# A change to a kernel

A Trainium2 kernel in Tile. Each change is traced through the code before it is run; then its result is given, and at the end why.

## The inputs

From the reference program:

~~~python
D_MODEL = 1024
BATCH = 1
SEQ = 256
DEPTH = 2
CTX_LEN = 256
GRID_W = 64
HEAD_DIM = 64
N_HEADS = 8
N_KV_HEADS = 2
GQA = N_HEADS // N_KV_HEADS
ATTN_WIDTH = N_HEADS * HEAD_DIM
KV_WIDTH = N_KV_HEADS * HEAD_DIM
WINDOW = 128
ATTN_BLOCK = 128
ATTN_SCALE = HEAD_DIM ** -0.5
ROPE_BASE = 10000.0
CONV_WIDTH = D_MODEL // 4
GM_WIDTH = D_MODEL // 4
GM_GROUPS = 4
GM_HEAD = GM_WIDTH // GM_GROUPS
CHUNK = 128
MIX_WIDTH = ATTN_WIDTH + CONV_WIDTH + GM_WIDTH
IN_WIDTH = ATTN_WIDTH + 2 * KV_WIDTH + 3 * CONV_WIDTH + 2 * GM_WIDTH
SPLIT_POINTS = (ATTN_WIDTH,
                ATTN_WIDTH + KV_WIDTH,
                ATTN_WIDTH + 2 * KV_WIDTH,
                ATTN_WIDTH + 2 * KV_WIDTH + CONV_WIDTH,
                ATTN_WIDTH + 2 * KV_WIDTH + 2 * CONV_WIDTH,
                ATTN_WIDTH + 2 * KV_WIDTH + 3 * CONV_WIDTH,
                ATTN_WIDTH + 2 * KV_WIDTH + 3 * CONV_WIDTH + GM_WIDTH)
N_GROUPS = 4
EXP_PER_GROUP = 8
TOP_K = 2
MOE_BLOCK = 128
def setup_inputs(seed=0):
    out = dict(first_inputs(seed))
    for name, value in second_inputs(seed + 1).items():
        if name != "x":
            out[name + "_2"] = value
    return out
def setup_inputs(seed=0):
    import zlib
    import numpy as np
    out = dict(_drawn_inputs(seed))
    spreads = {}
    factors = {'attn_sink': 8.0,
     'gm_bs': 5.396,
     'b_rg': 6.98,
     'b_re': 3.906,
     'swa_sinks_2': 8.0,
     'ssm_norm_w_2': 3.565,
     'norm_xq_w_2': 8.0,
     'norm_mem_w_2': 8.0}
    for name, (base, spread) in spreads.items():
        noise = np.random.default_rng([zlib.crc32(name.encode()), seed]).standard_normal(out[name].shape)
        drawn = base * np.exp(spread * noise) if base else spread * noise
        out[name] = __import__('jax').numpy.asarray(drawn.astype(out[name].dtype))
    for name, factor in factors.items():
        out[name] = (out[name] * factor).astype(out[name].dtype)
    return out
~~~

## The kernel

This version passes the check below. Parts that the changes do not touch are left out, as marked.

~~~python
import math
from collections import deque
from contextlib import ExitStack
import numpy as np
import concourse.bass as bass
import concourse.tile as tile
from concourse import mybir
from concourse.bass import ds
import concourse._compat as _compat
def _warn_once_fixed(msg, *args, **kwargs):
    pass
_compat.warn_once_per_call_stack = _warn_once_fixed
# ... lines 13 to 15 left out
BF = mybir.dt.bfloat16
# ... lines 17 to 20 left out
PSUM = bass.MemoryType.PSUM
DRAM = bass.MemoryType.DRAM
P = 128
D = 1024
KD = 8
S = 256
# ... lines 27 to 30 left out
NE = 32
# ... lines 32 to 36 left out
def make_plan(caps, order):
    lists = {"b": [], "m": [], "s": []}
    p = 0
    while p < len(caps):
# ... lines 41 to 44 left out
        else:
            n = P // c
            assert caps[p:p + n] == [c] * n
            lists["m" if c == 64 else "s"].append((c, list(range(p, p + n)), 0))
            p += n
    groups, blocks, stages = [], [], []
    for i, pat in enumerate(order):
        ids = list(range(len(groups), len(groups) + len(pat)))
        groups += [lists[ch].pop(0) for ch in pat]
        blocks.append(ids)
# ... lines 55 to 61 left out
def constants():
# ... lines 63 to 97 left out
    row, colp = (t // 64).astype(f), (t % 64).astype(f)
    ang = np.zeros((P, S), f)
    for d in range(P):
        pos = row if d % 64 < 32 else colp
# ... lines 102 to 111 left out
class Stream:
# ... lines 113 to 144 left out
    def push_kn(self, src, ks, n, level=0, queue=None):
        per = self.UNIT // n
        for k0 in range(0, ks, per):
            kk = min(per, ks - k0)
            def fn(t, k0=k0, kk=kk):
                with queue or ExitStack():
                    i = (self.nc.gpsimd if queue else self.nc.sync).dma_start(
                        t[:, :kk * n].rearrange("p (k f) -> p k f", k=kk),
                        src[k0 * P:(k0 + kk) * P].rearrange("(k p) f -> p k f", p=P)).ins
# ... lines 154 to 156 left out
    def push_ex(self, src, reg, k0, per, n):
        def fn(t):
            r = reg()
            self.last = self.nc.sync.dma_start(
                t[:, :per * n].rearrange("p (k f) -> p k f", k=per),
                src[ds(r, 1), k0 * P:(k0 + per) * P, :].rearrange("o (k p) f -> p (o k) f", p=P)).ins
        self.push(fn, 2)
    def get_kn(self, ks, n):
        per = self.UNIT // n
        units, views = [], []
        for k0 in range(0, ks, per):
            u = self.get()
            units.append(u)
            for k in range(min(per, ks - k0)):
                views.append(u[0][:, k * n:(k + 1) * n])
        return views, units
class Pair:
    def __init__(self, hi, lo):
        self.hi, self.lo = hi, lo
    def __getitem__(self, ix):
        return Pair(self.hi[ix], self.lo[ix])
class Kern:
# ... lines 179 to 189 left out
    def ev(self, out, in_, scale=None, bias=None, eng=None):
        nc = self.nc
        n = in_.free_size()
        if eng is None:
            eng = "act" if self.ld["act"] <= self.ld["dve"] else "dve"
        self.ld[eng] += n + 150
        if eng == "act":
            if scale is None and bias is None:
                nc.scalar.copy(out, in_)
            else:
                nc.scalar.activation(out, in_, AF.Identity, scale=1.0 if scale is None else scale,
                                     bias=0.0 if bias is None else bias)
        else:
            if scale is None and bias is None:
                nc.vector.tensor_copy(out, in_)
            elif bias is None:
                nc.vector.tensor_scalar(out, in_, scale, None, op0=OP.mult)
            else:
                nc.vector.tensor_scalar(out, in_, scale, bias, op0=OP.mult, op1=OP.add)
    def pt(self, tag="mm", shape=None, dt=F32):
        return self.ps.tile(shape or [P, 512], dt, name=self.nm("ps" + tag), tag=tag,
                            bufs={"mm": 4, "t": 2, "s": 2}[tag])
    def mm(self, out, lhsT, rhs, start, stop):
        return self.nc.tensor.matmul(out, lhsT, rhs, start=start, stop=stop).ins
# ... lines 214 to 220 stand in the diff
        if hi_eng == "act":
            self.nc.scalar.copy(out.hi, src)
        else:
            self.nc.vector.tensor_copy(out.hi, src)
        e = self.nc.vector if eng == "dve" else self.nc.gpsimd
        e.tensor_tensor(out.lo, src, out.hi.bitcast(F32), op=OP.subtract)
# ... lines 227 to 229 left out
    def get_split(self, n=256):
        ws = self.ws
        u = ws.get()
        if self.wsp:
            p = self.pair(self.wsp, [P, ws.UNIT], "wsplit", bufs=2)
        else:
            p = Pair(*(self.wb.tile([P, ws.UNIT], F32R, name=self.nm("wsplit"), tag=f"ws1_{self.wbi + z}", bufs=1)
                       for z in range(2)))
            self.wbi = 2 - self.wbi
        self.split(p, u[0], eng="dve")
        ws.done([u])
        return [p[:, k * n:(k + 1) * n] for k in range(ws.UNIT // n)]
# ... lines 242 to 244 left out
    def setup(self, es):
        nc, tc = self.nc, self.tc
        a = self.a
        cp = es.enter_context(tc.tile_pool(name="const", bufs=1))
# ... lines 249 to 270 left out
        self.identb = cp.tile([P, P], BF, name="identb")
        nc.vector.tensor_copy(self.identb, self.ident)
        self.mask = cp.tile([P, 3, P], BF, name="maskb")
# ... lines 274 to 287 left out
        ps = self.pt("s")
# ... lines 289 to 292 left out
    def ln_stats(self, pool, x):
# ... lines 294 to 297 left out
        mv = pool.tile([P, 2], F32, name=self.nm("bnmv"), tag="bnmv", bufs=4)
# ... lines 299 to 314 left out
        ps = self.pt("s")
# ... lines 316 to 318 left out
    def push_cols(self, w, c0, c1, level=0):
        for c in range(c0, c1, 256):
            self.ws.push_kn(w[:, c:c + 256], KD, 256, level)
# ... lines 322 to 331 left out
    def ada_chunk(self, l, n, pool):
        nc = self.nc
        ps = self.pt("mm")
# ... lines 335 to 340 left out
        self.ev(part, ps)
# ... lines 342 to 347 left out
    def bcast(self, pool, outs, cols):
        nc = self.nc
        n = len(outs)
        ps = self.pt("s")
        self.tr(ps[:8 * n, :P], cols)
# ... lines 353 to 356 left out
        for i, o in enumerate(outs):
            self.bc_last = nc.gpsimd.dma_start(o, row_b(d[8 * i:8 * i + 8, :], D)).ins
    def transposed_mod(self, pool, out, xs, A, B, c):
        nc = self.nc
        for k in range(0, KD, 2):
# ... lines 362 to 366 left out
            for kk in range(2):
                self.ev(x[:, kk, :], ps[:, kk * S:(kk + 1) * S], scale=A[:, k + kk, c:c + 1],
                        bias=B[:, k + kk, c:c + 1], eng="dve" if kk else "act")
            self.split(out[:, k:k + 2, c * S:(c + 1) * S], x)
    def raw_T(self, raw, xs, c):
        for k in range(0, KD, 2):
# ... lines 373 to 376 left out
            self.ev(raw[:, k:k + 2, c * S:(c + 1) * S], ps.rearrange("p (k t) -> p k t", k=2))
    def apply_mod(self, out, raw, A, B, k):
        for c in range(2):
            x = raw[:, k, c * S:(c + 1) * S]
            self.ev(x, x, scale=A[:, k, c:c + 1], bias=B[:, k, c:c + 1], eng="dve" if c else "act")
            self.split(out[:, k, c * S:(c + 1) * S], x, eng="pool" if k % 2 and not c else "dve")
    def fm(self, w, j, hT, n0, n1):
        ps = self.pt("mm")
        for k in range(KD):
            self.mm3(ps[:, :n1 - n0], w[k][:, j * P:(j + 1) * P], hT[:, k, n0:n1], k == 0, k == KD - 1)
        return ps[:, :n1 - n0]
# ... lines 388 to 394 stand in the diff
        t = pool.tile([P, S], F32, name=self.nm("ropet"), tag="ropet", bufs=2)
        nc.scalar.copy(t, ps)
        pr = self.pt("t")
        self.mm(pr[:, :S], R, t, True, True)
# ... lines 399 to 403 left out
    def softmax_pair(self, pool, sps, nk, scale, sink, P_out):
        nc = self.nc
        nh = len(sps)
        sm = lambda s: pool.tile([P, nh], F32, name=self.nm(s), tag=s, bufs=3)
        mx = sm("mx")
        for i, s in enumerate(sps):
            nc.vector.reduce_max(mx[:, i:i + 1], s[:, :nk], axis=AX.X)
        nm = sm("nm")
        if sink is not None:
            m = sm("m")
            nc.vector.scalar_tensor_tensor(m, mx, scale, sink, op0=OP.mult, op1=OP.max)
# ... lines 415 to 418 left out
        elif isinstance(scale, tuple):
            nc.vector.tensor_tensor(nm, mx, scale[1], op=OP.mult)
        else:
            nc.vector.tensor_scalar(nm, mx, -scale, None, op0=OP.mult)
        den = sm("den")
        for i, s in enumerate(sps):
            sc = scale[0][:, i:i + 1] if isinstance(scale, tuple) else scale
            nc.scalar.activation(P_out[i], s[:, :nk], AF.Exp, scale=sc, bias=nm[:, i:i + 1],
                                 accum_out=den[:, i:i + 1])
        rd = sm("rd")
        if sink is not None:
            nc.vector.tensor_tensor(den, den, es, op=OP.add)
        nc.vector.reciprocal(rd, den)
        for i in range(nh):
            nc.vector.tensor_scalar(P_out[i], P_out[i], rd[:, i:i + 1], None, op0=OP.mult)
    def gqa_attention(self, pool, qT, kdup, v, q0, keys, masks, sinkB, scale, out, gate=None):
        nc = self.nc
        nk = len(keys)
        assert keys == list(range(keys[0], keys[0] + nk))
# ... lines 438 to 457 stand in the diff
                for g0 in range(0, nk, 2):
                    g1 = min(nk, g0 + 2)
                    tp = self.pt("t")
                    for i in range(g0, g1):
                        for par in range(2):
                            o = ((i - g0) * 2 + par) * P
                            self.tr(tp[:, o:o + P], Pt[:, par, i * P:(i + 1) * P])
                    self.ev(PT[:, g0:g1, :, cc, :],
                            tp[:, :(g1 - g0) * 2 * P].rearrange("p (i r q) -> p i r q", r=2, q=P))
            for i, kt in enumerate(keys):
                for par in range(2):
                    b = 64 * par
                    self.mm(pov[b:b + 64, 2 * kv:2 * kv + 2, :], v[:, kt, 64 * kv:64 * kv + 64],
                            PT[:, i, par, :, :], i == 0, i == nk - 1)
        if gate is None:
            self.ev(out, pov)
        else:
            o = pool.tile([P, 4, P], F32, name=self.nm("ogate"), tag="ogate", bufs=1)
            nc.vector.tensor_tensor(o, pov, gate, op=OP.mult)
            self.split(out, o, eng="pool")
    def block1_layer(self, l, acc, hT, fill, after):
# ... lines 479 to 481 left out
        N = NT * P
        es = ExitStack()
        e2 = ExitStack()
        mp = e2.enter_context(tc.tile_pool(name=f"mix{l}", bufs=1))
        mixT = mp.tile([P, KD, N], F32, name=f"mixT{l}")
# ... lines 487 to 495 left out
        self.dense_in(l, last, NT, hT, fill, mixT)
# ... lines 497 to 502 left out
        if last:
            self.km = self.s2_es.enter_context(self.rpool("km"))
            mT = self.km.tile([P, KD, S], F32, name="memT", tag="K1", bufs=1)
# ... lines 506 to 513 left out
        tok = self.pair(es.enter_context(self.rpool(f"tokp{l}")), [P, NT, D], f"tok{l}")
        G2 = lp.tile([P, 1 if last else 2, D], F32, name=f"G2_{l}")
# ... lines 516 to 530 left out
    def dense_in(self, l, last, NT, hT, fill, mixT):
        nc, tc, a = self.nc, self.tc, self.a
        N = NT * P
        pq = nc.scalar if last else nc.sync
        with ExitStack() as es:
            dp = es.enter_context(self.rpool(f"din{l}"))
            c1 = dp.tile([P, 896], F32, name=f"c1_{l}")
# ... lines 538 to 546 left out
            get_split = lambda: pre.pop(0) if pre else self.get_split()
            sinkB = dp.tile([P, 8], F32, name=f"sinkB{l}")
            pq.dma_start(sinkB, row_b(a["attn_sink"][l], 8))
            with self.rpool(f"att{l}") as ap_:
                qT = dp.tile([P, 4, N], F32, name=f"qT{l}")
                kT = dp.tile([P, 512], F32, name=f"kT{l}")
# ... lines 553 to 636 left out
                for t in range(NT):
                    bs = dp.tile([P, 6], F32, name=self.nm("gbs"), tag="gbs", bufs=2)
                    nc.vector.bn_stats(bs, gv[:, t, :])
                    mv = dp.tile([P, 2], F32, name=self.nm("gmv"), tag="gmv", bufs=2)
# ... lines 641 to 672 left out
    def dense_out(self, l, last, NT, acc, mixT, wr, br, lgc, lbc, logits, tok, G2, mid):
# ... lines 674 to 677 left out
        with tc.tile_pool(name=f"dout{l}", bufs=1) as dp:
# ... lines 679 to 685 left out
            cols = dp.tile([P, 3, nw, KD], F32, name=f"rowc{l}")
# ... lines 687 to 763 left out
    def dense_out_tail(self, l, t, dp, acc, st, A, B, lin, lg, lb, pl, logits, tok, end):
        nc = self.nc
        z = acc[t]
        mv = dp.tile([P, 2], F32, name=self.nm("bnmv"), tag="bnmv", bufs=4)
# ... lines 768 to 774 left out
        nc.scalar.activation(z, z, AF.Identity, scale=rs, bias=nb)
# ... lines 776 to 784 left out
    def route(self, pool, lg, NT, M, gate):
# ... lines 786 to 810 left out
        m1, _, oh1 = first_max(el, self.w8, 8)
# ... lines 812 to 819 left out
        def gates():
# ... lines 821 to 839 left out
    def plan(self, pool, rp, NT, M, gate):
        nc = self.nc
        N = NT * P
# ... lines 843 to 885 left out
        pos = pool.tile([P, NT, NE], F32, name=self.nm("pos"))
# ... lines 887 to 940 left out
    def moe(self, l, NT, lp, tok, logits, acc, G2):
        nc, tc, a = self.nc, self.tc, self.a
        groups, blocks, stages = self.plans[NT]
        with (self.rpool if NT == 2 else lambda n: tc.tile_pool(name=n, bufs=1))(f"rt{l}") as rp:
            M = rp.tile([P, NT, NE], F32, name=f"M{l}")
            gate = rp.tile([P, NT, NE], F32, name=f"gate{l}")
            for ll, n in self.ADA_RT[l]:
                self.ada_chunk(ll, n, rp)
            gates = self.route(rp, logits, NT, M, gate)
# ... lines 950 to 961 left out
        if l:
            self.k0 = self.km.tile([P, KD, S], F32, name="mkT0", tag="K0", bufs=1)
# ... lines 964 to 981 left out
    def moe_main(self, l, NT, pl, tok, acc, G2):
        nc, tc = self.nc, self.tc
        N = NT * P
        groups, blocks, stages = self.plans[NT]
        who = (0, 0, 1, 1)[:NT]
        with tc.tile_pool(name=f"moeb{l}", bufs=1) as mp, tc.tile_pool(name=f"moe{l}", bufs=1) as mp0:
            T = lambda shape, tag, bufs, dt=F32: (mp0 if tag in ("xT", "G", "gcol") else mp).tile(
                shape, dt, name=self.nm(tag), tag=tag, bufs=bufs)
            def prep(b):
# ... lines 991 to 1014 left out
                def gates():
# ... lines 1016 to 1067 left out
            for si, (b, z, g) in enumerate(stages):
# ... lines 1069 to 1113 left out
                if not any(zz == "B" and bb == b for bb, zz, _ in stages[si:]) and b + 1 < len(blocks):
                    if not any(zz == "C" and bb == b and not any(z3 == "B" and b3 == b for b3, z3, _ in stages[x:])
                               for x, (bb, zz, _) in enumerate(stages[:si])):
                        nxt = prep(b + 1)
# ... lines 1118 to 1143 left out
    def fallback(self, l, NT, pl, tok, acc, G2, T):
# ... lines 1145 to 1147 left out
        with tc.If(fv > 0):
# ... lines 1149 to 1152 left out
            nc.vector.tensor_tensor(ov, pl["pos"], self.cap[NT][:, None, :].to_broadcast([P, NT, NE]), op=OP.is_ge)
# ... lines 1154 to 1164 left out
            with tc.For_i(0, NE, 1) as e:
# ... lines 1166 to 1169 left out
                def product(src, k, c, lhs, ps, first, last):
                    w = T([P, 512], "hT", 2)
                    nc.sync.dma_start(w, a[src][l][ds(e, 1), k * P:(k + 1) * P, c].rearrange("o p f -> p (o f)"))
                    for t in range(NT):
                        tp = self.pt("t")
                        self.tr(tp[:, 0:P], lhs(t))
                        xT = T([P, 512], "yh0", 1)[:, 0:P]
# ... lines 1177 to 1204 left out
    def ln_z(self, pool, r):
        rs, nb = self.ln_stats(pool, r)
        self.nc.scalar.activation(r, r, AF.Identity, scale=rs, bias=nb)
    def ln2(self, l, acc):
        nc, tc, a = self.nc, self.tc, self.a
        with tc.tile_pool(name=f"ln2_{l}", bufs=1) as dp:
            lg = dp.tile([P, D], F32, name=f"lng2_{l}")
            nc.scalar.dma_start(lg, row_b(a["ln2_g"][l], D))
            lb = dp.tile([P, D], F32, name=f"lnb2_{l}")
            nc.scalar.dma_start(lb, row_b(a["ln2_b"][l], D))
# ... lines 1215 to 1222 left out
    def rms_recip(self, pool, ss):
# ... lines 1224 to 1229 left out
        nc.scalar.activation(sd, ss, AF.Sqrt, bias=self.epsc, scale=1.0 / D)
# ... lines 1231 to 1233 left out
    def norm_T(self, hT, xs, ssq, wcol):
        nc = self.nc
        with self.rpool(self.nm("ntmp")) as tp:
            dg = []
            for t in range(2):
# ... lines 1239 to 1241 left out
                dg.append(d)
            for k in range(0, KD, 2):
                self.scaled_T(hT, xs, wcol, k, lambda o, i, t: self.mm(o, i, dg[t], True, True))
    def scaled_T(self, hT, xs, wcol, k, tr):
        nc = self.nc
        ps = self.pt("t")
# ... lines 1248 to 1250 left out
        for kk in range(2):
            o, p_ = hT[:, k + kk, :], ps[:, kk * S:(kk + 1) * S]
            w = wcol[:, k + kk:k + kk + 1]
            if not isinstance(o, Pair):
                nc.scalar.activation(o, p_, AF.Copy, scale=w)
                continue
            nc.scalar.activation(o.hi, p_, AF.Copy, scale=w)
            nc.vector.scalar_tensor_tensor(o.lo, p_, w, o.hi.bitcast(F32), op0=OP.mult, op1=OP.subtract)
    def push_block2(self, l):
        a = self.a
        w = a["w_in_2"][l]
        cols = lambda n, l: self.push_cols(a[n][l], 0, D)
        if l == 0:
            cols("w_mv_2", 0)
        self.push_cols(w, 0, 2816)
# ... lines 1266 to 1277 stand in the diff
            xp = pool or es.enter_context(self.rpool(f"memx{l}"))
            xs, ssq = [], []
            if pool:
                m = self.km.tile([P, 2, D], F32, name="memx0", tag="K0", bufs=1)
                nc.scalar.dma_start(m, a["mem_2"][0].rearrange("(t p) d -> p t d", p=P))
                xs = [m[:, t, :] for t in range(2)]
            else:
                with self.tc.issue_after(self.ws.last):
                    for t in range(2):
                        x = xp.tile([P, D], F32, name=self.nm("memx"))
                        nc.sync.dma_start(x, a["mem_2"][0, t * P:(t + 1) * P, :])
                        xs.append(x)
            for x in xs:
# ... lines 1291 to 1293 left out
                ssq.append(q)
            self.norm_T(mT, xs, ssq, self.prm[l]["nmw"] if wcol is None else wcol)
    def mem_k0(self, mT, mkT, us):
        for u in us:
            w, units = self.k0w[u]
            with self.tc.issue_after(self.pe_marks[u]) if u in [0, 1] else ExitStack():
                for j in range(2):
# ... lines 1301 to 1303 left out
                    self.ev(mkT[:, 2 * u + j, :], ps[:, :S], eng="act")
            self.ws.done(units)
    def mem_v0(self, mT, mv):
        for u in range(4):
            w, units = self.ws.get_kn(KD, 256)
            for t in range(2):
                ps = self.pt("mm")
                for k in range(KD):
# ... lines 1312 to 1324 stand in the diff
    def log1p_exp_neg_abs(self, pool, x, shape):
        nc = self.nc
        T = lambda n: pool.tile(shape, F32, name=self.nm(n), tag=n, bufs=1)
        e, w, ln, mk = T("lpe"), T("lpw"), T("lpl"), T("lpm")
        nc.vector.scalar_tensor_tensor(e, x, -1.0, x, op0=OP.mult, op1=OP.max)
        nc.scalar.activation(e, e, AF.Exp, scale=-1.0)
# ... lines 1331 to 1340 left out
    def params2_load(self, sp):
        nc, a = self.nc, self.a
        self.small = deque()
        load = lambda o, i: self.small.append(lambda: nc.sync.dma_start(o, i))
        self.c2 = sp.tile([P, 896], F32, name="c2")
        load(self.c2, a["cst_2"])
        self.prm = []
        for l in range(2):
            r = {}
            rows = r["rows"] = sp.tile([P, P], F32, name=f"rows{l}", tag=f"rows{l}", bufs=1)
# ... lines 1351 to 1359 left out
            def rowb(n, k):
                t = sp.tile([P, k], F32, name=self.nm(n))
                load(t, row_b(a[n][l], k))
                return t
            r["sinkB"] = rowb("swa_sinks_2", 8)
            dtb = r["dtb"] = sp.tile([P, 24], F32, name=f"dtb{l}")
# ... lines 1366 to 1368 left out
            dsk = r["dsk"] = sp.tile([P, 8], F32, name=f"dsk{l}")
            for par in range(2):
                src = a["d_skip_2"][l]
                load(dsk[64 * par:64 * par + 64, :],
                     bass.AP(tensor=src.tensor, offset=src.offset + par, ap=[[0, 64], [2, 8]]))
            self.prm.append(r)
    def params2(self, sp):
        nc, a = self.nc, self.a
        c2 = self.c2
        trif = sp.tile([P, S], F32, name="trif")
        nc.vector.tensor_copy(trif, self.tri[:, 0:S])
        sel3 = sp.tile([P, 24], BF, name="sel3")
        nc.vector.tensor_scalar(sel3, self.iota[:, 0:24], self.rcol[:, 2:3], None, op0=OP.is_equal)
        rsc = sp.tile([P, 1], F32, name="rsc")
        nc.vector.tensor_scalar(rsc, self.rcol[:, 2:3], 7.5, -9.0, op0=OP.is_lt, op1=OP.mult)
        nc.vector.tensor_scalar(rsc, rsc, 1.0, None, op0=OP.add)
        for l, r in enumerate(self.prm):
# ... lines 1386 to 1390 left out
            cols = sp.tile([P, n], F32, name=f"prm{l}")
# ... lines 1392 to 1405 left out
    def gates2(self, l, hT, dp):
        nc, r = self.nc, self.prm[l]
        fd = dp.tile([P, 2, 24], F32, name=f"fd{l}")
        ps = self.pt("s")
# ... lines 1410 to 1412 left out
        self.ev(fdT, ps[0:32, 0:S])
        ps = self.pt("s")
# ... lines 1415 to 1430 left out
        ps = self.pt("s")
# ... lines 1432 to 1436 left out
        dst = dp.tile([P, 16], F32, name=f"dst{l}")
        nc.vector.tensor_tensor(dst, ps[:, 32:48], nacs[:, 0, :], op=OP.add)
        nc.scalar.activation(dst, dst, AF.Exp)
        ps = self.pt("s")
        row = lambda i: L[:, i].rearrange("p r c -> p (r c)")
# ... lines 1442 to 1446 left out
        c3 = dp.tile([96, S], BF, name=f"c3{l}")
        nc.vector.tensor_copy(c3, x)
        part = dp.tile([96, S], BF, name=f"c3p{l}")
        nc.vector.tensor_tensor(x, x, c3, op=OP.subtract)
        nc.vector.tensor_copy(part, x)
        nc.gpsimd.tensor_copy(c3[32:64], part[32:64])
        nc.vector.tensor_tensor(x, x, part, op=OP.subtract)
        nc.gpsimd.tensor_copy(c3[64:96], x[64:96])
        return dt, nacs, dst, c3
    def row_of(self, l, h, n=P):
        return self.prm[l]["sel3"][0:96, h:h + 1].to_broadcast([96, n])
    def block2_layer(self, l, xs, ssq, start):
        nc, tc = self.nc, self.tc
        r = self.prm[l]
        with ExitStack() as es:
            ma = es.enter_context(self.rpool(f"b2m{l}"))
            mixA = self.pair(ma, [P, 8, S], f"mixA{l}")
            with ExitStack() as e2:
                dp = e2.enter_context(self.rpool(f"b2d{l}"))
                eh, e3 = ExitStack(), ExitStack()
                hT = self.pair(eh.enter_context(self.rpool(f"b2h{l}")), [P, KD, S], "h2T")
                self.norm_T(hT, xs, [q[:, 0:1] for q in ssq] if start else ssq, r["wmix"])
                if start:
                    start()
                gates = self.gates2(l, hT, dp)
                fx = eh.enter_context(self.rpool(f"fox{l}"))
                with tc.tile_pool(name=f"swa{l}", bufs=1) as sp:
                    sw = self.swa_proj(l, hT, sp)
                    self.swa_attention(sw, sp, r["sinkB"], mixA)
                    fo = self.fox_proj(l, hT, fx)
                sp = e3.enter_context(tc.tile_pool(name=f"ssm{l}", bufs=1))
                self.fox_attention(l, fo, gates[3], fx, mixA)
                zg, xT = self.ssm_proj(l, hT, sp)
                eh.close()
                rb = dp.tile([P, 2], F32, name=f"rb{l}")
                self.ssm(l, zg, xT, gates, e2, e3, xs, mixA, rb)
                e3.close()
                em = ExitStack()
                mp = em.enter_context(tc.tile_pool(name=f"ma{l}", bufs=1))
                hT = self.pair(mp, [P, KD, S], "hqT")
                dp = e2.enter_context(self.rpool(f"b2o{l}"))
                for u in range(4):
                    w = self.get_split()
                    for t in range(2):
                        ps = self.tm(w, self.mixB, t, 0, 256)
# ... lines 1492 to 1497 left out
    def swa_proj(self, l, hT, dp):
        nc, r = self.nc, self.prm[l]
        R, C, Sn = r["R"], r["C"], r["Sn"]
        qT = dp.tile([P, 4, S], F32, name=f"sqT{l}")
        kd = dp.tile([P, 2, S], F32, name=f"skd{l}")
        v = dp.tile([P, 2, P], F32, name=f"sv{l}")
        sg = dp.tile([P, 4, S], F32, name=f"sg{l}")
        for u in range(2):
            w = self.get_split()
            for j in range(2):
                self.rope(dp, qT[:, 2 * u + j, :], self.fm(w, j, hT, 0, S), R, C, Sn)
        kT = dp.tile([P, S], F32, name=f"skT{l}")
        w = self.get_split()
        self.rope(dp, kT, self.fm(w, 0, hT, 0, S), R, C, Sn)
        for q in range(2):
            ps = self.pt("t")
            self.mm(ps[:, :S], r["dup"][q], kT, True, True)
            self.ev(kd[:, q, :], ps[:, :S])
        vT = dp.tile([P, S], F32, name=f"svT{l}")
        self.ev(vT, self.fm(w, 1, hT, 0, S))
        ps = self.pt("t")
        for t in range(2):
            self.tr(ps[:, t * P:(t + 1) * P], vT[:, t * P:(t + 1) * P])
        self.ev(v.rearrange("p t f -> p (t f)"), ps[:, :S])
        for u in range(2):
            w = self.get_split()
            for j in range(2):
                nc.scalar.activation(sg[:, 2 * u + j, :], self.fm(w, j, hT, 0, S), AF.Silu)
        return qT, kd, v, sg
    def swa_attention(self, sw, dp, sinkB, mixT):
        qT, kd, v, sg = sw
        for qb in range(2):
            self.gqa_attention(dp, qT, kd, v, qb * P, [0] if qb == 0 else [0, 1],
                               {0: 0} if qb == 0 else {0: 2, 1: 0}, sinkB, 64 ** -0.5,
                               mixT[:, 0:4, qb * P:(qb + 1) * P], gate=sg[:, :, qb * P:(qb + 1) * P])
    def fox_proj(self, l, hT, dp):
        nc = self.nc
        qk = self.km.tile([P, KD, S], F32, name=f"fqk{l}", tag="K0" if l else "K1", bufs=1)
        qT, kT = qk[:, 0:4, :], qk[:, 4:8, :]
        v = dp.tile([P, 2, 512], F32, name=f"fv{l}")
        sg = dp.tile([P, 4, S], F32, name=f"fg{l}")
        for dstT in (qT, kT):
            for u in range(2):
                w = self.get_split()
                for j in range(2):
                    self.ev(dstT[:, 2 * u + j, :], self.fm(w, j, hT, 0, S))
        for u in range(2):
            w = self.get_split()
            for t in range(2):
                self.ev(v[:, t, u * 256:(u + 1) * 256], self.tm(w, hT, t, 0, 256))
        for u in range(2):
            w = self.get_split()
            for j in range(2):
                nc.scalar.activation(sg[:, 2 * u + j, :], self.fm(w, j, hT, 0, S), AF.Silu)
        return qT, kT, v, sg
    def fox_attention(self, l, fo, c3, dp, mixT):
        nc = self.nc
        qT, kT, v, sg = fo
        sc = 64 ** -0.5
        for qb in range(2):
# ... lines 1558 to 1573 stand in the diff
                for i in range(nk):
                    for par in range(2):
                        self.tr(tp[:, (i * 2 + par) * P:(i * 2 + par + 1) * P], Pt[:, par, i * P:(i + 1) * P])
                PT = dp.tile([P, nk, 2, P], F32, name=self.nm("fPT"), tag="fPT", bufs=2)
                self.ev(PT.rearrange("p i r q -> p (i r q)"), tp[:, :nk * 2 * P])
                for i in range(nk):
                    for par in range(2):
                        self.mm(pov[64 * par:64 * par + 64, c, :], v[:, i, (2 * c + par) * 64:(2 * c + par + 1) * 64],
                                PT[:, i, par, :], i == 0, i == nk - 1)
            o = dp.tile([P, 4, P], F32, name=self.nm("fo"), tag="fo", bufs=1)
            nc.vector.tensor_tensor(o, pov, sg[:, :, qb * P:(qb + 1) * P], op=OP.mult)
            self.split(mixT[:, 4:8, qb * P:(qb + 1) * P], o, eng="pool")
    def ssm_proj(self, l, hT, dp):
        nc, r = self.nc, self.prm[l]
        cw, cbias = r["cw"], r["cbias"]
        zg = dp.tile([P, 8, S], F32, name=f"zg{l}")
        for u in range(4):
            w = self.get_split()
            for j in range(2):
                nc.scalar.activation(zg[:, 2 * u + j, :], self.fm(w, j, hT, 0, S), AF.Silu)
        xT = dp.tile([P, 12, S], F32, name=f"xT{l}")
        for u in range(6):
            w = self.get_split()
            for j in range(2):
                i = 2 * u + j
                ps = self.fm(w, j, hT, 0, S)
                x = dp.tile([P, S + 3], F32, name=self.nm("cvu"), tag="cvu", bufs=2)
                nc.gpsimd.memset(x[:, 0:3], 0.0)
                nc.scalar.copy(x[:, 3:S + 3], ps)
                y = dp.tile([P, S], F32, name=self.nm("cvy"), tag="cvy", bufs=2)
                nc.scalar.activation(y, ps, AF.Identity, scale=cw[:, 36 + i:37 + i], bias=cbias[:, i:i + 1])
                for tap in range(3):
                    nc.vector.scalar_tensor_tensor(y, x[:, tap:tap + S], cw[:, 12 * tap + i:12 * tap + i + 1], y,
                                                   op0=OP.mult, op1=OP.add)
                nc.scalar.activation(xT[:, i, :], y, AF.Silu)
        return zg, xT
    def ssm(self, l, zg, xT, gates, es, e3, xs, mixA, rb):
        nc, r = self.nc, self.prm[l]
        dt, nacs, dst, c3 = gates
        dsk, wssm = r["dsk"], r["wssm"]
        mixB = self.mixB = self.pair(es.enter_context(self.rpool(f"mixB{l}")), [P, 8, S], f"mixB{l}")
        dp = e3.enter_context(self.rpool(f"ssc{l}"))
        xd = dp.tile([P, 2, D], F32, name=f"xd{l}")
        for t in range(2):
            for h in range(2):
                ps = self.pt("t")
                for k in range(4):
                    self.tr(ps[:, k * P:(k + 1) * P], xT[:, 4 * h + k, t * P:(t + 1) * P])
# ... lines 1622 to 1625 left out
        ps = self.pt("t")
        for g in range(2):
            self.tr(ps[:, g * P:(g + 1) * P], xT[:, 8 + g, 0:P])
        bt = dp.tile([P, 2, P], F32, name=f"bt{l}")
        self.ev(bt.rearrange("p g n -> p (g n)"), ps[:, :2 * P])
        xd2 = []
        for g in range(2):
            x = dp.tile([P, 8, 64], F32, name=self.nm("xd2"), tag="dM", bufs=3)
            nc.gpsimd.tensor_tensor(x, xd[:, 0, g * 512:(g + 1) * 512].rearrange("p (h d) -> p h d", h=8),
                                    dst[:, 8 * g:8 * g + 8][:, :, None].to_broadcast([P, 8, 64]), op=OP.mult)
            xd2.append(x)
        cbT = dp.tile([P, 2, 2, P], F32, name=f"cbT{l}")
        ps = self.pt("t")
        for t in range(2):
            for g in range(2):
                o = (2 * t + g) * P
                self.mm(ps[:, o:o + P], xT[:, 8 + g, t * P:(t + 1) * P], xT[:, 10 + g, t * P:(t + 1) * P], True, True)
        self.ev(cbT.rearrange("p t g l -> p (t g l)"), ps)
        stt = dp.tile([P, 2, 512], F32, name=f"state{l}")
        for g in range(2):
            ps = self.pt("mm")
            self.mm(ps, bt[:, g, :], xd2[g].rearrange("p h d -> p (h d)"), True, True)
            self.ev(stt[:, g, :], ps)
        pss = self.pt("s")
        def decay(c):
            g = c // 4
            pd = self.pt("mm")
            for par in range(2):
                o = par * S
                self.mm(pd[:, o:o + S], self.row_of(l, 8 + 2 * c + par), c3, True, False)
                for t in range(2):
                    self.mm(pd[:, o + t * P:o + (t + 1) * P], self.identb, self.mask[:, 1, :], False, t == 1)
            M = dp.tile([P, 2, 2, P], F32, name=self.nm("dM"), tag="dM", bufs=3)
            for par in range(2):
                for t in range(2):
                    h = 2 * c + par
                    nc.scalar.activation(M[:, par, t, :], pd[:, (2 * par + t) * P:(2 * par + t + 1) * P], AF.Exp,
# ... lines 1663 to 1665 left out
        nxt = decay(0)
        for c in range(8):
            g = c // 4
            M, nxt = nxt, decay(c + 1) if c < 7 else None
            if c % 2 == 0:
                w = self.get_split()
            py = self.pt("mm")
            for t in range(2):
                for par in range(2):
                    h = 2 * c + par
                    self.mm(py[64 * par:64 * par + 64, t * P:(t + 1) * P], xd[:, t, h * 64:(h + 1) * 64],
                            M[:, par, t, :], True, True)
            pe = self.pt("t")
            for par in range(2):
                self.mm(pe[64 * par:64 * par + 64, 0:P], self.row_of(l, 8 + 2 * c + par, 64), c3[:, P:S], True, True)
            self.mm(pe[:, P:2 * P], stt[:, g, (c % 4) * P:(c % 4 + 1) * P], xT[:, 10 + g, P:S], True, True)
# ... lines 1682 to 1685 left out
            nc.vector.scalar_tensor_tensor(y, xT[:, c, :], dsk[:, c:c + 1], py[:, 0:S], op0=OP.mult, op1=OP.add)
            nc.vector.tensor_tensor(y[:, P:S], y[:, P:S], E, op=OP.add)
            o = zg[:, c, :]
            nc.gpsimd.tensor_tensor(o, o, y, op=OP.mult)
            m = mixB[:, c, :]
            nc.scalar.activation(m.hi, o, AF.Copy, scale=wssm[:, c:c + 1])
            nc.vector.scalar_tensor_tensor(m.lo, o, wssm[:, c:c + 1], m.hi.bitcast(F32), op0=OP.mult, op1=OP.subtract)
# ... lines 1693 to 1697 left out
            ps = self.tm(w, mixA, t, 0, 256)
            o = xs[t][:, u * 256:(u + 1) * 256]
            nc.vector.tensor_tensor(o, o, ps, op=OP.add)
        for t in range(2):
            nc.vector.reduce_sum(rb[:, t:t + 1], pss[:, 8 * t:8 * t + 8], axis=AX.X)
        nc.scalar.activation(rb, rb, AF.Sqrt, scale=1.0 / 1024, bias=self.epsc)
        nc.vector.reciprocal(rb, rb)
    def mem_attention(self, l, xs, ssq, dp, hT):
# ... lines 1706 to 1718 stand in the diff
            nc.vector.tensor_scalar(sc[1], sc[0], -1.0, None, op0=OP.mult)
            qT = dp.tile([P, KD, S], F32, name=f"mqT{l}")
            for u in range(4):
                w = self.get_split()
# ... lines 1723 to 1735 stand in the diff
                for m in range(2):
                    for qb in range(2):
                        self.tr(tp[:, m * S + qb * P:m * S + (qb + 1) * P], Pt[:, qb, m * P:(m + 1) * P])
                PT = dp.tile([P, 2, S], F32, name=self.nm("mPT"), tag="mPT", bufs=2)
                self.ev(PT.rearrange("p m q -> p (m q)"), tp)
                po = self.pt("s")
                for d in range(2):
                    for m in range(2):
                        self.mm(po[:, d * S:(d + 1) * S], mv[:, m, h * S + d * P:h * S + (d + 1) * P], PT[:, m, :],
                                m == 0, m == 1)
# ... lines 1746 to 1753 stand in the diff
                    ps = self.tm(w, oT, t, 0, 256)
# ... lines 1755 to 1760 stand in the diff
        nc, a, tc = self.nc, self.a, self.tc
        with ExitStack() as es:
            self.kp = es.enter_context(self.rpool("kv"))
            self.kv = [(self.k0, self.kp.tile([P, 2, D], F32, name="mv0", tag="mv", bufs=1))]
            ssq = [self.kp.tile([P, 4], F32, name=f"ssq{t}") for t in range(2)]
# ... lines 1766 to 1769 left out
            def start():
                self.mem_v0(self.mT, self.kv[0][1])
            self.block2_layer(0, xs, ssq, start)
            self.block2_layer(1, xs, ssq, None)
            with self.rpool("fin") as fp:
                fw = fp.tile([P, D], F32, name="fw")
                nc.gpsimd.dma_start(fw, row_b(a["final_norm_w_2"], D))
                for t in range(2):
                    rs = self.rms_recip(fp, ssq[t])
                    o = fp.tile([P, D], F32, name=f"fo{t}")
# ... lines 1780 to 1783 left out
def body(tc, a, stop=None):
    nc = tc.nc
    k = Kern(tc, a)
    with ExitStack() as es:
        k.dr = es.enter_context(tc.tile_pool(name="dr", bufs=1, space=DRAM))
        k.ps = es.enter_context(tc.tile_pool(name="ps", bufs=1, space=PSUM))
# ... lines 1790 to 1797 left out
        acc = [xp.tile([P, D], F32, name=f"xs{t}") for t in range(2)]
        ec = ExitStack()
        cp = ec.enter_context(tc.tile_pool(name="xc", bufs=1))
        acc += [cp.tile([P, D], F32, name=f"cs{t}") for t in range(2)]
        for i, n in enumerate(("x", "x", "ctx", "ctx")):
            nc.sync.dma_start(acc[i], a[n][0, (i % 2) * P:(i % 2 + 1) * P, :])
        k.push_dense(0, 0)
        def fill0(hT, pre):
            with k.rpool("xin") as xp:
                raw = xp.tile([P, KD, 512], F32, name="xraw")
                for n in range(4):
                    k.ada_chunk(0, n, xp)
                    if n == 3:
                        pre.append(k.get_split())
# ... lines 1812 to 1817 left out
        nxt = {}
# ... lines 1819 to 1865 left out
~~~

## The check

Each version is built for the chip and then run in the instruction-level simulator with its race detector on. The run must end, and the outputs must be finite and agree with the reference within bounds. A version can fail by a data race, a semaphore race, a deadlock, NaN or inf, wrong values, a read of memory that it has not written, or a refusal by the build. The simulator fills memory that was never written with NaN and refuses most reads of bytes that still belong to an earlier tile. Tile gives a tile its slot at its first write; tiles of one tag take their slots in the order in which the code first writes them, while other ready work may be reordered; a deadlock over slots is found when the kernel is built.

## Change 1, to the kernel above

~~~diff
--- before.py
+++ after.py
@@ -214,7 +214,7 @@
     def mm3(self, out, lhsT, rhs, start, stop):
         self.mm(out, lhsT.hi, rhs.hi, start, False)
         self.mm(out, lhsT.hi, rhs.lo, False, False)
-        self.mm(out, lhsT.lo, rhs.hi, False, stop)
+        return self.mm(out, lhsT.lo, rhs.hi, False, stop)
     def pair(self, pool, shape, name, bufs=1):
         return Pair(*(pool.tile(shape, F32R, name=self.nm(name + z), tag=name + z, bufs=bufs) for z in "hl"))
     def split(self, out, src, eng="dve", hi_eng="act"):
@@ -388,7 +388,7 @@
     def tm(self, w, hT, t, c0, c1):
         ps = self.pt("mm")
         for k in range(KD):
-            self.mm3(ps[:, :c1 - c0], hT[:, k, t * P:(t + 1) * P], w[k][:, c0:c1], k == 0, k == KD - 1)
+            self.pe_last = self.mm3(ps[:, :c1 - c0], hT[:, k, t * P:(t + 1) * P], w[k][:, c0:c1], k == 0, k == KD - 1)
         return ps[:, :c1 - c0]
     def rope(self, pool, out, ps, R, C, Sn):
         nc = self.nc
@@ -438,20 +438,31 @@
         k0 = keys[0] * P
         po = self.pt("s")
         pov = po.rearrange("p (c q) -> p c q", c=4)
+        pack = nk <= 2
+        def scores(c):
+            bank = None
+            sps = []
+            for par in range(2):
+                b = 64 * par
+                o = par * nk * P if pack else 0
+                if not o:
+                    bank = self.pt("mm")
+                ps = bank[:, o:o + nk * P]
+                self.mm(ps, qT[b:b + 64, c, q0:q0 + P], kdup[b:b + 64, c // 2, k0:k0 + nk * P], True, not masks)
+                for i, (pos, m) in enumerate(masks.items()):
+                    self.mm(ps[:, pos * P:(pos + 1) * P], self.identb, self.mask[:, m, :], False, i == len(masks) - 1)
+                sps.append(ps)
+            return sps
+        ahead = pack or True
+        nxt = scores(0) if ahead else None
         for kv in range(2):
             PT = pool.tile([P, nk, 2, 2, P], F32, name=self.nm("PT"), tag="PT", bufs=1)
             for cc in range(2):
                 c = 2 * kv + cc
-                sps = []
-                for par in range(2):
-                    b = 64 * par
-                    ps = self.pt("mm")
-                    self.mm(ps[:, :nk * P], qT[b:b + 64, c, q0:q0 + P],
-                            kdup[b:b + 64, kv, k0:k0 + nk * P], True, not masks)
-                    for i, (pos, m) in enumerate(masks.items()):
-                        self.mm(ps[:, pos * P:(pos + 1) * P], self.identb, self.mask[:, m, :], False,
-                                i == len(masks) - 1)
-                    sps.append(ps)
+                if ahead:
+                    sps, nxt = nxt, scores(c + 1) if c < 3 else None
+                else:
+                    sps = scores(c)
                 Pt = pool.tile([P, 2, nk * P], F32, name=self.nm("Pt"), tag="Pt", bufs=2)
                 self.softmax_pair(pool, sps, nk * P, scale, None if sinkB is None else sinkB[:, 2 * c:2 * c + 2],
                                   [Pt[:, i, :] for i in range(2)])
@@ -1266,12 +1277,13 @@
         self.push_cols(w, 2824, 5896)
         for h in range(2):
             self.push_cols(a["w_out_2"][l][h * D:(h + 1) * D], 0, D)
+        cols("w_mq_2", l)
         if l == 0:
             cols("w_mk_2", 1)
-        cols("w_mq_2", l)
+            self.push_cols(a["w_mv_2"][1], 0, 768)
+        cols("w_mo_2", l)
         if l == 0:
-            cols("w_mv_2", 1)
-        cols("w_mo_2", l)
+            self.push_cols(a["w_mv_2"][1], 768, D)
     def mem_T(self, l, mT, pool=None, wcol=None):
         nc, a = self.nc, self.a
         with ExitStack() as es:
@@ -1312,13 +1324,13 @@
                     self.mm(ps[:, :S], mT[:, k, t * P:(t + 1) * P], w[k], k == 0, k == KD - 1)
                 self.ev(mv[:, t, u * 256:(u + 1) * 256], ps[:, :S])
             self.ws.done(units)
-    def mem_k(self, hT, mkT):
-        for u in range(4):
+    def mem_k(self, hT, mkT, us):
+        for u in us:
             w = self.get_split()
             for j in range(2):
                 self.ev(mkT[:, 2 * u + j, :], self.fm(w, j, hT, 0, S))
-    def mem_v(self, hT, mv):
-        for u in range(4):
+    def mem_v(self, hT, mv, us):
+        for u in us:
             w = self.get_split()
             for t in range(2):
                 self.ev(mv[:, t, u * 256:(u + 1) * 256], self.tm(w, hT, t, 0, 256))
@@ -1558,16 +1570,21 @@
             nk = qb + 1
             po = self.pt("s")
             pov = po.rearrange("p (c q) -> p c q", c=4)
-            for c in range(4):
+            def scores(c):
+                bank = self.pt("mm")
                 sps = []
                 for par in range(2):
                     b = 64 * par
                     h = 2 * c + par
-                    ps = self.pt("mm")
-                    self.mm(ps[:, :nk * P], qT[b:b + 64, c, qb * P:(qb + 1) * P], kT[b:b + 64, c, 0:nk * P], True, False)
-                    self.mm(ps[:, :nk * P], self.row_of(l, h), c3[:, 0:nk * P], False, False)
+                    ps = bank[:, par * nk * P:(par + 1) * nk * P]
+                    self.mm(ps, qT[b:b + 64, c, qb * P:(qb + 1) * P], kT[b:b + 64, c, 0:nk * P], True, False)
+                    self.mm(ps, self.row_of(l, h), c3[:, 0:nk * P], False, False)
                     self.mm(ps[:, qb * P:nk * P], self.identb, self.mask[:, 0, :], False, True)
                     sps.append(ps)
+                return sps
+            nxt = scores(0)
+            for c in range(4):
+                sps, nxt = nxt, scores(c + 1) if c < 3 else None
                 Pt = dp.tile([P, 2, nk * P], F32, name=self.nm("fPt"), tag="fPt", bufs=2)
                 self.softmax_pair(dp, sps, nk * P, sc, None, [Pt[:, i, :] for i in range(2)])
                 tp = self.pt("t")
@@ -1706,13 +1723,13 @@
         nc = self.nc
         mkT, mv = self.kv[l]
         with ExitStack() as es:
+            more = lambda h: None
             if l == 0:
                 kp = es.enter_context(self.tc.tile_pool(name="mem1", bufs=1))
                 m1 = self.pair(kp, [P, KD, S], "memT1")
                 self.mem_T(1, m1)
-                self.kv.append((self.km.tile([P, KD, S], F32, name="mkT1", tag="K1", bufs=1), None))
-            if l == 0:
-                self.mem_k(m1, self.kv[1][0])
+                k1 = self.km.tile([P, KD, S], F32, name="mkT1", tag="K1", bufs=1)
+                more = lambda h: self.mem_k(m1, k1, [h])
             sc = [dp.tile([P, 2], F32, name=f"msc{l}{i}") for i in range(2)]
             for t in range(2):
                 nc.vector.tensor_scalar(sc[0][:, t:t + 1], self.rms_recip(dp, ssq[t]), 1.0 / 16, None, op0=OP.mult)
@@ -1723,13 +1740,17 @@
                 for j in range(2):
                     self.ev(qT[:, 2 * u + j, :], self.fm(w, j, hT, 0, S))
             oT = self.pair(dp, [P, KD, S], "hqT")
+            def scores(h):
+                ps = self.pt("mm")
+                for qb in range(2):
+                    for d in range(2):
+                        self.mm(ps[:, qb * S:(qb + 1) * S], qT[:, 2 * h + d, qb * P:(qb + 1) * P],
+                                mkT[:, 2 * h + d, :], d == 0, d == 1)
+                return [ps[:, 0:S], ps[:, S:2 * S]]
+            nxt = scores(0)
             for h in range(4):
-                sps = []
-                for qb in range(2):
-                    ps = self.pt("mm")
-                    for d in range(2):
-                        self.mm(ps[:, :S], qT[:, 2 * h + d, qb * P:(qb + 1) * P], mkT[:, 2 * h + d, :], d == 0, d == 1)
-                    sps.append(ps)
+                sps, nxt = nxt, scores(h + 1) if h < 3 else None
+                more(h)
                 Pt = dp.tile([P, 2, S], F32, name=self.nm("mPt"), tag="mPt", bufs=2)
                 self.softmax_pair(dp, sps, S, tuple(sc), None, [Pt[:, i, :] for i in range(2)])
                 tp = self.pt("t")
@@ -1746,8 +1767,9 @@
                 o = Pair(*(z[:, 2 * h:2 * h + 2, :].rearrange("p d q -> p (d q)") for z in (oT.hi, oT.lo)))
                 self.split(o, po)
             if l == 0:
-                self.kv[1] = (self.kv[1][0], self.kp.tile([P, 2, D], F32, name="mv1", tag="mv", bufs=1))
-                self.mem_v(m1, self.kv[1][1])
+                v1 = self.kp.tile([P, 2, D], F32, name="mv1", tag="mv", bufs=1)
+                self.kv.append((k1, v1))
+                self.mem_v(m1, v1, range(3))
             for u in range(4):
                 w = self.get_split()
                 for t in range(2):
@@ -1755,6 +1777,9 @@
                     o = xs[t][:, u * 256:(u + 1) * 256]
                     nc.vector.tensor_tensor(o, o, ps, op=OP.add)
                     self.square_sum(dp, o, ssq[t][:, u:u + 1])
+            if l == 0:
+                with self.tc.issue_after(self.pe_last):
+                    self.mem_v(m1, v1, range(3, 4))
     def block2_prepare(self):
         self.params2(self.sp2)
     def block2(self, xs, out):
~~~

### Trace

1. The diff, hunk by hunk.
- `mm3` returns its last matmul. `tm` stores it in `self.pe_last`.
- `gqa_attention`: `scores(c)` is issued one step ahead. With `pack = nk <= 2`, both `par` halves share one "mm" PSUM tile. The key index becomes `c // 2`.
- `push_block2`: weight order becomes mq, mk1, mv1[0:768], mo, mv1[768:1024].
- `mem_k`, `mem_v` take a unit list `us`.
- `fox_attention`: one "mm" tile per `c`, `par` at columns `par*nk*P`, one step ahead.
- `mem_attention`: `k1` (tag "K1") is filled by `more(h)` inside the head loop. One "mm" tile holds both `qb`, one step ahead. `v1` (tag "mv") gets units 0..2, then unit 3 under `issue_after(self.pe_last)`.

2. Stream order, l = 0. `push_cols` pushes one [KD, 256] piece per 256 columns, and each `get_split` takes one. Pushed: mq 4, mk 4, mv 3 (c = 0, 256, 512), mo 4, mv 1 (c = 768). Taken: qT loop 4, `more(0..3)` 4, `mem_v(..., range(3))` 3, output loop 4, `range(3, 4)` 1. Both lists total 16 in the same order. For l = 1: mq 4, mo 4, and `more` is empty. `w_mv_2[1]` columns 768:1024 land in `mv[:, t, 768:1024]`, matching u = 3.

3. "mm" slots, `bufs` 4.
- gqa unpacked (nk = 3 or 4, if block 1 calls it so; those calls are left out): `o = 0` for both `par`, so two tiles per `scores`. scores(0) and scores(1) hold 4 slots. scores(2) needs those of scores(0), released by softmax(0), which uses no "mm" tile. The transposes for c = 0 use tag "t" and are traced before scores(2). No cycle forms.
- gqa packed and fox: 2 tiles live.
- mem_attention, h = 0: scores(0), scores(1), `fm` j = 0, `fm` j = 1 make 4. h = 1: scores(2) takes the slot of scores(0), freed after softmax(0); the `fm` tiles of `more(0)` were already evacuated by `ev`. h = 3: scores(3) plus two `fm`, 3 slots. Every release depends only on earlier-traced work.

4. Written-bits in shared banks. The Trainium skill, PSUM — Partial Sum Buffer, states that `first_mm` clears bits, not data, over the bank on the written quadrants. Does a second start break an open group? gqa, swa qb = 1, nk = 2: par 0 at columns 0:256 runs start, mask pos 0 (0:128), mask pos 1 (128:256, stop). Only then does par 1 start at 256:512. fox: par 0 runs its three matmuls, then par 1. mem: qb 0 runs d = 0, 1, then qb 1. Each group closes before the next opens, and the finished data stays readable. Widths peak at 2·2·128 = 512 fp32, one bank.

5. Row tiles in the shared bank. The score matmul reads `qT[b:b + 64, ...]` and `kdup[b:b + 64, ...]` with `b = 64 * par`. par 0 takes partitions 0..63 and par 1 takes 64..127, so these are different row tiles. Both write 128 output partitions. The passing code gave each `par` its own `self.pt("mm")`. After the change `bank` is renewed only `if not o`, so packed par 1 writes par 0's bank. The same PSUM page states that different row tiles may not access one bank at once, that software must synchronise them, and that a collision was measured. Tile gives two TensorE writes queue order only, which is not enough across row tiles. What lies between the two writes in each case?

6. With masks. swa qb = 0: rows 0..63 write columns 0:128, `identb` × `mask` (all 128 rows) adds onto 0:128, then rows 64..127 write 128:256. fox: rows 0..63, then `row_of` (rows 0..95), then `identb` (rows 0..127), then rows 64..127. The full-row matmul overlaps both row groups, so the two half-row writes are not neighbours in the array. It carries no semaphore, however. The `row_of` write on rows 0..95 into one bank with a half-row write existed before. New is the pair of disjoint row tiles in one bank with no wait between them. The Trainium skill does not say that an intervening full-array matmul counts as the required synchronisation, so this case stays open.

7. Without masks. The signature supports `masks` empty: `True, not masks`. Block 1 carries two context tiles (`acc` holds "x", "x", "ctx", "ctx"; `NT` depends on `last`), CTX_LEN = 256 is 2 key tiles. A context query over context keys has nk = 2 and no window, so `pack` is true and the mask loop runs zero trips. The sequence is then `mm(bank[:, 0:256], rows 0..63, True, True)` directly followed by `mm(bank[:, 256:512], rows 64..127, True, True)`. The Trainium skill, TensorE: Matmul & The Clock Gate, states that matmuls in distinct row groups run concurrently, a few ns apart. Both write the same bank on all four quadrants, 256 columns each. The call in `dense_in` is left out, so this case rests on the shapes and the `not masks` branch only; the packing itself is printed and no line orders the two writes.

8. mem_attention scores use full 128-row operands `qT[:, 2h+d, ...]` and `mkT[:, 2h+d, :]`, one row tile, so queue order is enough there. ScalarE and VectorE reads of a shared tile are serialised per bank by Tile.

9. Writers before readers. `k1[:, 2h+j, :]` is written for h = 0..3, j = 0..1, all 8 slices, before layer 1 reads `self.kv[1]`. Its "K1" slot was held by `fqk0`, last read in `fox_attention(0)`, traced earlier. `v1` shares the single "mv" slot with `mv0`; its first write follows the head loop holding mv0's last read, at h = 3. Unit 3 is traced inside the `with ExitStack()` that keeps `m1` alive. `self.kv.append((k1, v1))` gives index 1 once.

10. `issue_after(self.pe_last)`: `pe_last` is the last matmul of the output loop (u = 3, t = 1), captured on entry. The edges point backward in trace order, and that matmul needs nothing from unit 3. `c // 2` equals `kv` for c = 0..3 (0, 0, 1, 1). No SBUF tile is added.

11. Weighing. Stream order, slots, written-bits and first writes all close. The one open fault is two different row tiles writing one PSUM bank with only queue order between them, new in `gqa_attention` and `fox_attention`. It is sharpest in an unmasked packed call, which would come first, in block 1, layer 0. The masked cases may be shielded by the full-row matmul. The forecast is a PSUM bank conflict reported as a race, with a pass possible if every packed call carries a mask and that shielding counts.

Verdict before the run: it fails with a data race (chance of passing: 30 in 100).

### Result

The version failed with a data race.

~~~text
PsumBankConflict: PSUM bank conflict (core 0): PE WRITE(psmm_179_1012) and the earlier PE WRITE(psmm_179_1012) both use PSUM bank 3, partitions 0-31, and nothing orders them: the earlier instruction is PE instruction #413 and engine PE is only synchronized with PE instructions through #385. PSUM collision: two Tensor Engine matmuls from different row tiles (stationary operands at SBUF partitions 0 and 64, tiling mode 64x128) write the same PSUM bank quadrant (partitions 0-127 and 0-127) without ordering. The PE array runs different row tiles of one tiling mode concurrently; on trn2 this is NRT error 1004 (PSUM_COLLISION) at 4 or more fp32 columns per matmul and silently wrong sums at 1-2 columns.
Prior Instruction I-1013 :  PE Matmult out=[dt.float32@psmm_179_1012_set:[[512, 128], [1, 256]]] in=[dt.float32@kd0_363_set+256:[[1024, 64], [1, 256]], dt.float32@qT0_361_set+256:[[2048, 64], [1, 128]]] start_tensor_calc=True stop_tensor_calc=True tile_size=(64, 128) tile_position=(0, 0) 
Current Instruction I-1014 :  PE Matmult out=[dt.float32@psmm_179_1012_set+256:[[512, 128], [1, 256]]] in=[dt.float32@kd0_363_set+65792:[[1024, 64], [1, 256]], dt.float32@qT0_361_set+131328:[[2048, 64], [1, 128]]] start_tensor_calc=True stop_tensor_calc=True tile_size=(64, 128) tile_position=(64, 0)  update:S[PE_49]+=2
~~~

## Trying a fix

Step 7 found this fault. I-1013 and I-1014 are `par` 0 and 1 of an unmasked call (both start and stop), stationary rows 0 and 64, offset 256 = `par * nk * P`. Each row tile needs its own bank; `fox_attention` packs `par` alike, so it is mended too.

~~~diff
--- before.py
+++ after.py
@@ -439,14 +439,9 @@
         po = self.pt("s")
         pov = po.rearrange("p (c q) -> p c q", c=4)
-        pack = nk <= 2
         def scores(c):
-            bank = None
             sps = []
             for par in range(2):
                 b = 64 * par
-                o = par * nk * P if pack else 0
-                if not o:
-                    bank = self.pt("mm")
-                ps = bank[:, o:o + nk * P]
+                ps = self.pt("mm")[:, :nk * P]
                 self.mm(ps, qT[b:b + 64, c, q0:q0 + P], kdup[b:b + 64, c // 2, k0:k0 + nk * P], True, not masks)
                 for i, (pos, m) in enumerate(masks.items()):
@@ -454,5 +449,5 @@
                 sps.append(ps)
             return sps
-        ahead = pack or True
+        ahead = True
         nxt = scores(0) if ahead else None
         for kv in range(2):
@@ -1572,10 +1567,9 @@
             pov = po.rearrange("p (c q) -> p c q", c=4)
             def scores(c):
-                bank = self.pt("mm")
                 sps = []
                 for par in range(2):
                     b = 64 * par
                     h = 2 * c + par
-                    ps = bank[:, par * nk * P:(par + 1) * nk * P]
+                    ps = self.pt("mm")[:, :nk * P]
                     self.mm(ps, qT[b:b + 64, c, qb * P:(qb + 1) * P], kT[b:b + 64, c, 0:nk * P], True, False)
                     self.mm(ps, self.row_of(l, h), c3[:, 0:nk * P], False, False)
~~~

Two live "mm" tiles never share a bank, so row tiles 0 and 64 no longer meet, masked or not. Looking one step ahead now holds two tiles for each of two `scores` calls, exactly the four slots. `scores(c + 2)` waits only for the softmax of `c`, traced earlier and free of "mm" tiles, so no cycle forms. The packed memory scores, the weight order and `issue_after` stay; a fault there, hidden so far by the early stop, is the remaining risk. Chance of passing: 87 in 100.

The patched version passed the check.

The run confirms that separate banks per `par` remove the conflict, and that the look-ahead, the weight order, `issue_after` and the packed memory scores pass with them; the patched version was not run on a chip. The patch cures the fault. It gives up the packing in `gqa_attention` and `fox_attention`. No run tested the `fox_attention` hunk alone, so its need is not proven.

## Why change 1 failed

The rule stands in the message and in the Trainium skill, PSUM — Partial Sum Buffer: different row tiles may not write one bank at once, and software must order them. A chip would meet this fault: the matmuls are 256 columns wide, and both name error 1004 at 4 or more.

The original kernel ran the same two matmuls, protected by one `self.pt("mm")` per `par`.

The trace in hindsight. The forecast before the run of change 1 was right. Step 5 found the rule and the shared `bank`; step 7 decided it, predicting the exact pair. Step 7 rested on the left-out call in `dense_in`; the message confirms nk = 2 and empty masks. Step 3's unpacked case also rested on left-out calls; in the patched version every `gqa_attention` call takes that two-tile form, and it built and ran.

Step 6's doubt stays open: whether a full-row matmul shields the masked `swa_attention` and fox cases was not run, since the first check stopped earlier and the patched version drops that packing in both places. The patched version keeps the `qb`-shared bank of step 8 and passes, which agrees with that step.

To carry over. When a change packs two matmul outputs into one PSUM tile, compare the start partitions of their operands: different row tiles of one tiling mode, such as 0 and 64, that write the same quadrant need separate banks, or a real wait or an explicit drain between them. Trace the call in which the optional matmuls between them, here the masks, run zero times.
